# Joined high/low moving operand for the transposed projections, with permuted matmul columns and a separate add after evacuation

A Trainium2 kernel in Tile, reviewed for correctness before it was run.

## The reference

~~~python
import math
import jax, jax.numpy as jnp
from jax import lax
import numpy as np
D_MODEL = 1024
BATCH = 1
SEQ = 256
DEPTH = 2
D_FF = 2816
D_MIX = D_MODEL
HEAD_DIM = 64
A_HEADS = 4
A_DIM = A_HEADS * HEAD_DIM
CHUNK = 128
B_GROUPS = 4
B_DIM = B_GROUPS * HEAD_DIM
B_CONV = 3
C_HEADS = 8
C_DIM = C_HEADS * HEAD_DIM
C_CONV = 4
RG_C = 8.0
IN_COLS = 2 * A_DIM + 3 * B_DIM + 2 * C_DIM
ALPHA = (2.0 * DEPTH) ** 0.25
BETA = (8.0 * DEPTH) ** -0.25
LN_EPS = 1e-5
kernel_name = "hybrid_sgu_shortconv_rglru_macaron_deepnorm"
def layer_norm(x, g, b):
    xf = x.astype(jnp.float32)
    mu = jnp.mean(xf, axis=-1, keepdims=True)
    xc = xf - mu
    var = jnp.mean(xc * xc, axis=-1, keepdims=True)
    y = xc * lax.rsqrt(var + LN_EPS) * g.astype(jnp.float32) + b.astype(jnp.float32)
    return y.astype(x.dtype)
def swiglu(x, w_gate, w_up, w_down):
    return (jax.nn.silu(x @ w_gate) * (x @ w_up)) @ w_down
def causal_dwconv(x, w):
    k_width = w.shape[0]
    s = x.shape[1]
    xp = jnp.pad(x, ((0, 0), (k_width - 1, 0), (0, 0)))
    y = xp[:, 0:s] * w[0]
    for k in range(1, k_width):
        y = y + xp[:, k:k + s] * w[k]
    return y
def mixer_spatial_gating(z, ln_g, ln_b, w_s, b_s):
    z = jax.nn.gelu(z)
    u, v = jnp.split(z, 2, axis=-1)
    v = layer_norm(v, ln_g, ln_b)
    bsz, s, _ = v.shape
    vc = v.reshape(bsz, s // CHUNK, CHUNK, A_HEADS, HEAD_DIM)
    mask = jnp.tril(jnp.ones((CHUNK, CHUNK), dtype=bool))
    w = jnp.where(mask[None], w_s, jnp.zeros_like(w_s))
    mixed = jnp.einsum('hts,bnshd->bnthd', w, vc) + b_s.T[None, None, :, :, None]
    return u * mixed.reshape(bsz, s, A_DIM)
def mixer_short_conv(z, conv_w):
    b_gate, c_gate, xin = jnp.split(z, 3, axis=-1)
    return b_gate * causal_dwconv(c_gate * xin, conv_w)
def _lru_combine(left, right):
    a1, b1 = left
    a2, b2 = right
    return a1 * a2, a2 * b1 + b2
def mixer_rglru(z, conv_w, conv_b, w_a, b_a, w_i, b_i, lam):
    gate, xr = jnp.split(z, 2, axis=-1)
    xr = causal_dwconv(xr, conv_w) + conv_b
    bsz, s, _ = xr.shape
    xh = xr.reshape(bsz, s, C_HEADS, HEAD_DIM)
    r = jax.nn.sigmoid(jnp.einsum('bshd,hde->bshe', xh, w_a) + b_a).reshape(bsz, s, C_DIM)
    i = jax.nn.sigmoid(jnp.einsum('bshd,hde->bshe', xh, w_i) + b_i).reshape(bsz, s, C_DIM)
    log_a = -RG_C * r.astype(jnp.float32) * jax.nn.softplus(-lam.astype(jnp.float32))
    a = jnp.exp(log_a)
    mult = jnp.sqrt(jnp.maximum(1.0 - jnp.exp(2.0 * log_a), 0.0))
    bx = mult * (i * xr).astype(jnp.float32)
    _, h = lax.associative_scan(_lru_combine, (a, bx), axis=1)
    return jax.nn.gelu(gate) * h.astype(gate.dtype)
def setup_inputs(seed: int = 0) -> dict:
    key = jax.random.key(seed)
    ks = jax.random.split(key, 24)
    def nrm(k, shape, fan_in, scale=1.0):
        return jax.random.normal(k, shape, jnp.float32) * (scale * fan_in ** -0.5)
    x = jax.random.normal(ks[0], (BATCH, SEQ, D_MODEL), jnp.float32)
    ln_g = 1.0 + 0.02 * jax.random.normal(ks[1], (DEPTH, 3, D_MODEL), jnp.float32)
    ln_b = 0.02 * jax.random.normal(ks[2], (DEPTH, 3, D_MODEL), jnp.float32)
    ffn_w_gate = nrm(ks[3], (DEPTH, 2, D_MODEL, D_FF), D_MODEL)
    ffn_w_up = nrm(ks[4], (DEPTH, 2, D_MODEL, D_FF), D_MODEL)
    ffn_w_down = nrm(ks[5], (DEPTH, 2, D_FF, D_MODEL), D_FF, BETA)
    w_in = nrm(ks[6], (DEPTH, D_MODEL, IN_COLS), D_MODEL)
    sgu_ln_g = 1.0 + 0.02 * jax.random.normal(ks[7], (DEPTH, A_DIM), jnp.float32)
    sgu_ln_b = 0.02 * jax.random.normal(ks[8], (DEPTH, A_DIM), jnp.float32)
    sgu_w = nrm(ks[9], (DEPTH, A_HEADS, CHUNK, CHUNK), CHUNK)
    sgu_b = 1.0 + 0.02 * jax.random.normal(ks[10], (DEPTH, A_HEADS, CHUNK), jnp.float32)
    sconv_w = nrm(ks[11], (DEPTH, B_CONV, B_DIM), B_CONV)
    rg_conv_w = nrm(ks[12], (DEPTH, C_CONV, C_DIM), C_CONV)
    rg_conv_b = 0.02 * jax.random.normal(ks[13], (DEPTH, C_DIM), jnp.float32)
    rg_w_a = nrm(ks[14], (DEPTH, C_HEADS, HEAD_DIM, HEAD_DIM), HEAD_DIM)
    rg_b_a = 0.02 * jax.random.normal(ks[15], (DEPTH, C_HEADS, HEAD_DIM), jnp.float32)
    rg_w_i = nrm(ks[16], (DEPTH, C_HEADS, HEAD_DIM, HEAD_DIM), HEAD_DIM)
    rg_b_i = 0.02 * jax.random.normal(ks[17], (DEPTH, C_HEADS, HEAD_DIM), jnp.float32)
    u = jax.random.uniform(ks[18], (DEPTH, C_DIM), jnp.float32, minval=0.9, maxval=0.999)
    a0 = u ** (1.0 / RG_C)
    rg_lambda = jnp.log(a0) - jnp.log1p(-a0)
    w_out = nrm(ks[19], (DEPTH, D_MIX, D_MODEL), D_MIX, BETA)
    return {"x": x, "ln_g": ln_g, "ln_b": ln_b, "ffn_w_gate": ffn_w_gate, "ffn_w_up": ffn_w_up,
            "ffn_w_down": ffn_w_down, "w_in": w_in, "sgu_ln_g": sgu_ln_g, "sgu_ln_b": sgu_ln_b,
            "sgu_w": sgu_w, "sgu_b": sgu_b, "sconv_w": sconv_w, "rg_conv_w": rg_conv_w,
            "rg_conv_b": rg_conv_b, "rg_w_a": rg_w_a, "rg_b_a": rg_b_a, "rg_w_i": rg_w_i,
            "rg_b_i": rg_b_i, "rg_lambda": rg_lambda, "w_out": w_out}
def reference(x, ln_g, ln_b, ffn_w_gate, ffn_w_up, ffn_w_down, w_in, sgu_ln_g, sgu_ln_b,
              sgu_w, sgu_b, sconv_w, rg_conv_w, rg_conv_b, rg_w_a, rg_b_a, rg_w_i, rg_b_i,
              rg_lambda, w_out):
    split_a = 2 * A_DIM
    split_b = split_a + 3 * B_DIM
    for l in range(DEPTH):
        f = swiglu(x, ffn_w_gate[l, 0], ffn_w_up[l, 0], ffn_w_down[l, 0])
        x = layer_norm(ALPHA * x + 0.5 * f, ln_g[l, 0], ln_b[l, 0])
        z = x @ w_in[l]
        z_a = z[..., :split_a]
        z_b = z[..., split_a:split_b]
        z_c = z[..., split_b:]
        y_a = mixer_spatial_gating(z_a, sgu_ln_g[l], sgu_ln_b[l], sgu_w[l], sgu_b[l])
        y_b = mixer_short_conv(z_b, sconv_w[l])
        y_c = mixer_rglru(z_c, rg_conv_w[l], rg_conv_b[l], rg_w_a[l], rg_b_a[l],
                          rg_w_i[l], rg_b_i[l], rg_lambda[l])
        y = jnp.concatenate([y_a, y_b, y_c], axis=-1) @ w_out[l]
        x = layer_norm(ALPHA * x + y, ln_g[l, 1], ln_b[l, 1])
        f = swiglu(x, ffn_w_gate[l, 1], ffn_w_up[l, 1], ffn_w_down[l, 1])
        x = layer_norm(ALPHA * x + 0.5 * f, ln_g[l, 2], ln_b[l, 2])
    return x
_first_inputs = setup_inputs
def setup_inputs(seed=0):
    import zlib
    import numpy as np
    out = dict(_first_inputs(seed))
    spreads = {}
    factors = {'sgu_ln_g': 8.0,
     'sgu_ln_b': 8.0,
     'sgu_b': 8.0,
     'rg_conv_b': 2.99,
     'rg_b_a': 8.0,
     'rg_b_i': 8.0}
    for name, (base, spread) in spreads.items():
        noise = np.random.default_rng([zlib.crc32(name.encode()), seed]).standard_normal(out[name].shape)
        drawn = base * np.exp(spread * noise) if base else spread * noise
        out[name] = __import__('jax').numpy.asarray(drawn.astype(out[name].dtype))
    for name, factor in factors.items():
        out[name] = (out[name] * factor).astype(out[name].dtype)
    return out
_narrow_inputs = setup_inputs
def setup_inputs(seed=0):
    out = dict(_narrow_inputs(seed))
    wider = {'sgu_ln_g': 5.19, 'sgu_ln_b': 5.38, 'sgu_b': 3.69, 'rg_b_a': 12.0, 'rg_b_i': 6.35}
    for name, times in wider.items():
        mean = out[name].mean()
        out[name] = (mean + times * (out[name] - mean)).astype(out[name].dtype)
    return out
_drawn_inputs = setup_inputs
def setup_inputs(seed=0):
    import zlib
    import numpy as np
    out = dict(_drawn_inputs(seed))
    spreads = {}
    factors = {}
    for name, (base, spread) in spreads.items():
        noise = np.random.default_rng([zlib.crc32(name.encode()), seed]).standard_normal(out[name].shape)
        drawn = base * np.exp(spread * noise) if base else spread * noise
        out[name] = __import__('jax').numpy.asarray(drawn.astype(out[name].dtype))
    for name, factor in factors.items():
        out[name] = (out[name] * factor).astype(out[name].dtype)
    return out
~~~

## The kernel before

This version passed the check below.

~~~python
import contextlib
import math
import numpy as np
import concourse.bass as bass
import concourse.tile as tile
from concourse import mybir
from concourse.masks import make_identity
F32 = mybir.dt.float32
F32R = mybir.dt.float32r
AF = mybir.ActivationFunctionType
ALU = mybir.AluOpType
PSUM = bass.MemoryType.PSUM
P = 128
D = 1024
S = 256
L = 2
DFF = 2816
KD = D // P
NF = DFF // P
ALPHA = (2.0 * L) ** 0.25
EPS = 1e-5
RING = 12
RAW = 6
LINE = 64
OFF_X = 0
OFF_W = 16
OFF_H = 28
RUN, RUNS = 4, 4
TAIL = 6
TR0, TR1 = 4, 6
TAIL_OUT = 6
WARM = 4
C_UV = 0
C_B = 512
C_C = 768
C_X = 1024
C_GATE = 1280
C_XR = 1792
MIX_ORDER = ("xr0", "g2", "xr1", "g3", "xr2", "xr3", "c0", "x0", "c1", "x1", "b0", "b1")
MIX_BASE = {"xr": C_XR, "g": C_GATE, "c": C_C, "x": C_X, "b": C_B}
OUT_ROWS = (0, 1, 4, 5, 6, 7, 2, 3)
PW = 0
PB = 16
PBA = 20
PBI = 24
PLAM = 28
PS = 32
NPRM = 38
def ffn_units(layer, i):
    if layer == 0 and i == 0:
        head = [("first", 0, 256)]
    else:
        head = [("nat", 0, 256), ("nat", 256, 128), ("T", 384, 128)]
    done = sum(n for _, _, n in head)
    return head + [("T", c, 256) for c in range(done, DFF, 256)]
class Buf:
    count = 0
    def __init__(self, name, shape, dtype=F32, grain=64, psum=False, phase=None, root=None, off=None):
        self.off = off
        self.name, self.shape, self.dtype = name, tuple(shape), dtype
        self.psum, self.phase, self.grain = psum, phase, grain
        self.root = root or self
        n = math.prod(self.shape)
        if root is None:
            self.tile = None
            self.base = Buf.count
            Buf.count += -(-n // grain)
        self.index = np.arange(n).reshape(self.shape) // grain + self.root.base
        self.memo = {}
    def allocate(self, pool):
        if self.off is None:
            self.tile = pool.tile([P, *self.shape], self.dtype, name=self.name)
            return
        n, o = math.prod(self.shape), self.off % 8
        t = pool.tile([P, n + 8], self.dtype, name=self.name)[:, o:o + n]
        self.tile = t.rearrange("p (a b) -> p a b", b=self.shape[1])
        pool.tile([P, LINE - 8], F32, name=self.name + "_fill")
    def alias(self, shape):
        return Buf(self.name, shape, self.dtype, self.grain, self.psum, self.phase, self.root)
    def __getitem__(self, idx):
        if not isinstance(idx, tuple):
            idx = (idx,)
        key = str(idx)
        if key not in self.memo:
            self.memo[key] = View(self, idx)
        return self.memo[key]
    @property
    def all(self):
        return self[(slice(None),) * len(self.shape)]
    def ap(self):
        t = self.root.tile
        if self.shape == self.root.shape:
            return t
        flat = t
        if len(self.root.shape) > 1:
            names = "abcd"[:len(self.root.shape)]
            flat = t.rearrange(f"p {' '.join(names)} -> p ({' '.join(names)})")
        if len(self.shape) == 1:
            return flat
        names = "abcd"[:len(self.shape)]
        return flat.rearrange(f"p ({' '.join(names)}) -> p {' '.join(names)}",
                              **{n: s for n, s in zip(names[1:], self.shape[1:])})
class View:
    def __init__(self, buf, idx):
        self.buf, self.idx = buf, idx
        sel = buf.index[idx]
        self.n = sel.size
        self.cells = frozenset(np.unique(sel).tolist())
        if buf.phase is not None:
            self.open = frozenset([buf.phase])
        else:
            self.open = frozenset()
        self.psum = buf.psum
    def ap(self, dtype=None):
        a = self.buf.ap()[(slice(None),) + self.idx]
        return a if dtype is None else a.bitcast(dtype)
class Op:
    __slots__ = ("eng", "cost", "fn", "succ", "npred", "ready", "late", "n", "tail", "ideal")
class Program:
    LAT = 140.0
    def __init__(self):
        self.ops = []
        self.writer, self.readers = {}, {}
    def add(self, eng, cost, reads, writes, fn, tail=0.0, after=()):
        o = Op()
        o.eng, o.cost, o.fn, o.tail = eng, cost, fn, tail
        o.succ, o.npred, o.ready, o.n = {}, 0, 0.0, len(self.ops)
        preds = {}
        def dep(p, lat):
            if p is not o:
                preds[p.n] = max(preds.get(p.n, 0.0), lat)
        r, w = set(), set()
        for v in reads:
            r |= v.cells | v.open if isinstance(v, View) else v
        for v in writes:
            if isinstance(v, View):
                w |= v.cells
                r |= v.open
            else:
                w |= v
        for c in r:
            p = self.writer.get(c)
            if p is not None:
                dep(p, self.lat(p, o) + p.tail)
            self.readers.setdefault(c, []).append(o)
        for c in w:
            p = self.writer.get(c)
            if p is not None:
                dep(p, self.lat(p, o) + p.tail)
            for p in self.readers.get(c, ()):
                dep(p, self.lat(p, o) if p.eng != o.eng else 0.0)
            self.writer[c] = o
            self.readers[c] = []
        for p in after:
            dep(p, 0.0)
        for n, lat in preds.items():
            self.ops[n].succ[o.n] = lat
            o.npred += 1
        self.ops.append(o)
        return o
    def lat(self, p, o):
        if p.eng == o.eng:
            return 0.0 if p.eng in "TX" else 130.0
        if "X" in (p.eng, o.eng):
            return 0.0
        return 200.0 if p.eng == "T" else self.LAT
    def issue(self):
        ops = self.ops
        t = 5000.0
        for o in ops:
            o.late = math.inf
            o.ideal = None
            if o.eng == "T":
                o.late = o.ideal = t
                t += o.cost
        for o in reversed(ops):
            for s, lat in o.succ.items():
                o.late = min(o.late, ops[s].late - lat - o.cost)
            if o.late == math.inf:
                o.late = t
        engines = sorted({o.eng for o in ops})
        free = {e: 0.0 for e in engines}
        avail = {e: [] for e in engines}
        slip = 0.0
        for o in ops:
            if o.npred == 0:
                avail[o.eng].append(o)
        left = len(ops)
        def choose(e):
            a = avail[e]
            if not a:
                return None
            t = free[e]
            if e in "ST":
                z = min(a, key=lambda o: (max(o.ready, t), o.n))
                return max(z.ready, t), z
            y = min(a, key=lambda o: (o.late, o.n))
            if y.ready <= t:
                return t, y
            now = [o for o in a if o.ready <= t]
            lim = max(y.ready, y.late + slip)
            fit = [o for o in now if t + o.cost <= lim]
            if fit:
                return t, min(fit, key=lambda o: (o.late, o.n))
            z = min(a, key=lambda o: (max(o.ready, t), o.late, o.n))
            if now:
                z = y
            return max(z.ready, t), z
        while left:
            best = None
            for e in engines:
                c = choose(e)
                if c and (best is None or c[0] < best[0]):
                    best = c
            start, o = best
            avail[o.eng].remove(o)
            end = start + o.cost
            free[o.eng] = end
            if o.ideal is not None:
                slip = max(0.0, start - o.ideal)
            o.fn()
            for s, lat in o.succ.items():
                q = ops[s]
                q.ready = max(q.ready, end + lat)
                q.npred -= 1
                if q.npred == 0:
                    avail[q.eng].append(q)
            left -= 1
        self.end = max(free.values())
def build(tc, a):
    nc = tc.nc
    V, A, G, T = nc.vector, nc.scalar, nc.gpsimd, nc.tensor
    nblk = a["w"].shape[0]
    st = contextlib.ExitStack()
    pr = Program()
    def ap(v, dtype=None):
        return v.ap(dtype) if isinstance(v, View) else v
    def views(*vs):
        return [v for v in vs if isinstance(v, View)]
    def act(out, in_, func, scale=1.0, bias=0.0):
        ptrs = len(views(scale, bias))
        cost = in_.n / 1.2 + (50 if in_.psum else 92) + 93 * ptrs
        pr.add("A", cost, views(in_, scale, bias), [out], lambda: A.activation(
            out=ap(out), in_=ap(in_), func=func, scale=ap(scale), bias=ap(bias)))
    def tt(out, in0, in1, op, eng="V", as32=False, cost=None):
        cost = cost or out.n / 0.96 + 69
        e = V if eng == "V" else G
        pr.add(eng, cost, [in0, in1], [out], lambda: e.tensor_tensor(
            out=ap(out), in0=ap(in0), in1=ap(in1, F32 if as32 else None), op=op))
    def ts(out, in0, s1, s2, op0, op1=None):
        fast = 0.96 if in0.psum else 1.92
        cost = in0.n / fast + 69 + 50 * len(views(s1, s2))
        kw = {} if op1 is None else {"op1": op1}
        pr.add("V", cost, views(in0, s1, s2), [out], lambda: V.tensor_scalar(
            out=ap(out), in0=ap(in0), scalar1=ap(s1), scalar2=ap(s2), op0=op0, **kw))
    def stt(out, in0, s, in1, op0, op1):
        cost = out.n / 0.96 + 69 + 60 * len(views(s))
        pr.add("V", cost, views(in0, s, in1), [out], lambda: V.scalar_tensor_tensor(
            out=ap(out), in0=ap(in0), scalar=ap(s), in1=ap(in1), op0=op0, op1=op1))
    def copy(out, in_):
        act(out, in_, AF.Copy)
    def split(out_h, out_l, src):
        copy(out_h, src)
        tt(out_l, src, out_h, ALU.subtract, as32=True)
    def walk(x):
        return x.rearrange("p (a b c) -> p b a c", b=RUNS, c=RUN)
    def mm(out, lhsT, rhs, start, stop, cost=None, runs=None):
        cost = cost or out.n / 2.4 + 2.3
        def go():
            x = ap(rhs) if runs is None else walk(ap(rhs))[:, runs]
            T.matmul(out=ap(out), lhsT=ap(lhsT), rhs=x, start=start, stop=stop)
        pr.add("T", cost, [lhsT, rhs], [out], go)
    def transpose(out, in_):
        pr.add("T", 109.0, [in_, ident.all], [out], lambda: T.transpose(
            out=ap(out), in_=ap(in_), identity=ap(ident.all)))
    def dma(out, src, eng="S", after=()):
        e = nc.sync if eng == "S" else G
        n = out.n * P * 4 / 360.0 if isinstance(out, View) else 0.0
        pr.add("S", n, [], [out], lambda: e.dma_start(out=ap(out), in_=src), tail=2000.0, after=after)
    cbufs, opened = [], {}
    def buf(name, shape, dtype=F32, pool=None, **kw):
        b = Buf(name, shape, dtype, phase=opened.get(pool), **kw)
        (cbufs if pool is None else phases[pool]).append(b)
        return b
    phases = {}
    stack = []
    def phase(name):
        cell = ("phase", name)
        phases[name] = []
        prev = [c for n, c in opened.items()]
        opened[name] = cell
        def go():
            if stack:
                stack.pop().close()
            s = contextlib.ExitStack()
            p = s.enter_context(tc.tile_pool(name=name, bufs=1))
            for b in sorted(phases[name], key=lambda b: b.off is None):
                b.allocate(p)
            stack.append(s)
        pr.add("X", 0.0, [], [frozenset([cell, *prev[-1:]])], go)
    xTh = buf("xTh", (KD, S), F32R, off=OFF_X)
    xTl = buf("xTl", (KD, S), F32R, off=OFF_X)
    xn = [buf(f"xn{h}", (D,)) for h in range(2)]
    ident = buf("ident", (P,), grain=P)
    prm = buf("prm", (L, NPRM), grain=L * NPRM)
    der = buf("der", (L, 12), grain=12)
    mhalf = buf("mhalf", (1,))
    quarter = buf("quarter", (1,))
    gB = buf("gB", (D,), grain=512)
    bB = buf("bB", (D,), grain=512)
    raw = [buf(f"raw{i}", (D,), grain=256) for i in range(RAW)]
    wh = [buf(f"wh{i}", (D,), F32R, grain=256) for i in range(RING)]
    wl = [buf(f"wl{i}", (D,), F32R, grain=256) for i in range(RING)]
    st_b = [buf(f"st{i}", (3, 6), grain=6) for i in range(2)]
    mv_b = [buf(f"mv{i}", (2,)) for i in range(2)]
    ve_b = [buf(f"ve{i}", (1,)) for i in range(2)]
    rs_b = [buf(f"rs{i}", (1,)) for i in range(2)]
    sp_b = [buf(f"sp{i}", (4,)) for i in range(6)]
    banks = [buf(f"bank{i}", (512,), psum=True, grain=512) for i in range(8)]
    bank_fifo = list(banks)
    def bank(*shape):
        b = bank_fifo.pop(0)
        return b.alias(shape) if shape else b
    def unbank(b):
        bank_fifo.append(b.root)
    pos = {"blk": 0}
    loaded = {"n": 0}
    def stream(upto, part=None):
        assert upto <= pos["blk"] + RING
        while loaded["n"] < min(upto, nblk):
            i = loaded["n"]
            r, h, l = raw[i % RAW], wh[i % RING], wl[i % RING]
            sl = slice(0, D) if part is None else slice(part * 512, part * 512 + 512)
            dma(r[sl], a["w"][i][:, sl])
            split(h[sl], l[sl], r[sl])
            if part == 0:
                return
            loaded["n"] += 1
    def take(n):
        b = pos["blk"]
        pos["blk"] += n
        stream(pos["blk"])
        return list(range(b, b + n))
    ALL = slice(0, RUNS)
    def mm_nat(acc, lh, ll, h, l, start, stop, runs=ALL):
        mm(acc, lh, h, start, False, runs=runs)
        mm(acc, lh, l, False, False, runs=runs)
        mm(acc, ll, h, False, stop, runs=runs)
    def mm_T(out, h, l, k):
        mm(out, h, xTh[k, :], k == 0, False)
        mm(out, h, xTl[k, :], False, False)
        mm(out, l, xTh[k, :], False, k == KD - 1)
    def nat_step(acc, blks, k, h):
        per = KD // len(blks)
        n = D // per
        i = blks[k // per] % RING
        o = (k % per) * n
        hs = slice(h * P, (h + 1) * P)
        mm_nat(acc[:n], xTh[k, hs], xTl[k, hs], wh[i][o:o + n], wl[i][o:o + n], k == 0, k == KD - 1)
    def sub_T(out, blk):
        i = blk % RING
        for k in range(KD):
            ks = slice(k * P, (k + 1) * P)
            mm_T(out, wh[i][ks], wl[i][ks], k)
    def rstd_of(var, eps, j):
        ts(ve_b[j].all, var, eps, None, ALU.add)
        tt(rs_b[j].all, ve_b[j].all, mhalf.all, ALU.pow, eng="G", cost=460.0)
        return rs_b[j].all
    class LN:
        def __init__(self, h, accs, scale, eps, last):
            self.h, self.accs, self.scale, self.eps, self.last = h, accs, scale, eps, last
        def stats(self, c):
            acc, cs = self.accs[c]
            x = xn[self.h][cs]
            stt(x, x, self.scale, acc[:x.n], ALU.mult, ALU.add)
            unbank(acc)
            s = st_b[self.h][c, :]
            pr.add("V", x.n / 0.96 + 69, [x], [s], lambda: V.bn_stats(out=ap(s), in_=ap(x)))
        def finish(self):
            h = self.h
            mv, s = mv_b[h], st_b[h][:len(self.accs), :]
            pr.add("V", 80.0, [s], [mv.all], lambda: V.bn_aggr(out=ap(mv.all), in_=ap(s)))
            rs = rstd_of(mv[1:2], self.eps, h)
            for _, cs in self.accs:
                x = xn[h][cs]
                stt(x, x, mv[0:1], gB[cs], ALU.subtract, ALU.mult)
                stt(x, x, rs, bB[cs], ALU.mult, ALU.add)
                if self.last:
                    o = a["out"][h * P:(h + 1) * P, cs]
                    pr.add("S", 50.0, [x], [], lambda o=o, x=x: nc.sync.dma_start(out=o, in_=ap(x)))
        def trans(self, c):
            t = bank(4, P)
            for k in range(4):
                kk = c * 4 + k
                transpose(t[k, :], xn[self.h][kk * P:(kk + 1) * P])
            hs = slice(self.h * P, (self.h + 1) * P)
            ks = slice(c * 4, (c + 1) * 4)
            split(xTh[ks, hs], xTl[ks, hs], t.all)
            unbank(t)
    def load_gb(layer, n, after=()):
        dma(gB.all, a["ln_g"][layer, n].partition_broadcast(P), after=after)
        dma(bB.all, a["ln_b"][layer, n].partition_broadcast(P), after=after)
    def down(lh, ll, n, tail, scale, eps, last, nxt):
        halves = [slice(0, 512), slice(512, D)]
        cols = [halves, [slice(0, 512), slice(512, 768), slice(768, D)] if last else halves]
        accs = [[(bank(), cs) for cs in cols[h]] for h in range(2)]
        blks = []
        def step(f, h, c):
            hs = slice(h * P, (h + 1) * P)
            acc, cs = accs[h][c]
            i = blks[f] % RING
            at, per = cs.start // 512 * 512, 512 // RUNS
            ws = slice(at, at + 512)
            runs = slice((cs.start - at) // per, (cs.stop - at) // per)
            mm_nat(acc[:cs.stop - cs.start], lh[f, hs], ll[f, hs], wh[i][ws], wl[i][ws], f == 0, f == n - 1, runs)
        for f in range(n - tail):
            blks += take(1)
            for h in range(2):
                for c in range(len(cols[h])):
                    step(f, h, c)
        ln0 = LN(0, accs[0], scale, eps, last)
        blks += take(tail)
        for c in range(2):
            for f in range(n - tail, n):
                step(f, 0, c)
            ln0.stats(c)
        ln0.finish()
        ln1 = LN(1, accs[1], scale, eps, last)
        end = tail if last else 2
        for j, f in enumerate(range(n - tail, n - end)):
            for c in range(len(cols[1])):
                step(f, 1, c)
            if not last and j >= tail - 4:
                ln0.trans(j - (tail - 4))
        for c in range(len(cols[1])):
            for f in range(n - end, n):
                step(f, 1, c)
            ln1.stats(c)
        ln1.finish()
        if nxt:
            load_gb(*nxt)
        return ln1
    def ffn(layer, i, ln_prev, nxt, mid=None):
        units = ffn_units(layer, i)
        nat = [u for u in units if u[0] == "nat"]
        last = layer == L - 1 and i == 1
        name = f"f{layer}{i}"
        phase(name)
        hTh = buf("hTh", (NF, S), F32R, name, off=OFF_H)
        hTl = buf("hTl", (NF, S), F32R, name, off=OFF_H)
        th = buf("th", (2, S), F32, name)
        hh = buf("hh", (2, S), F32, name)
        thn = buf("thn", (S,), F32, name) if nat else None
        todo = []
        ublk = [take(n // 64) for _, _, n in nat]
        for h in range(2):
            for j, (_, c0, n) in enumerate(nat):
                acc = bank()
                for k in range(KD):
                    at = (j * KD + k, h)
                    if at in ((TR0, 0), (TR1, 0)):
                        ln_prev.trans(0 if at[0] == TR0 else 1)
                    nat_step(acc, ublk[j], k, h)
                act(thn[:n], acc[:n], AF.Tanh, scale=0.5)
                stt(thn[:n], thn[:n], 1.0, acc[:n], ALU.add, ALU.mult)
                hn = buf(f"hn{j}{h}", (n,), F32, name)
                tt(hn.all, thn[:n], acc[n:2 * n], ALU.mult)
                unbank(acc)
                todo.append((c0 // P, n // P, h, hn))
        def hT(f, n, h, hn):
            t = bank(4, P)
            for j in range(n):
                transpose(t[j, :], hn[j * P:(j + 1) * P])
            hs = slice(h * P, (h + 1) * P)
            split(hTh[f:f + n, hs], hTl[f:f + n, hs], t[0:n, :])
            unbank(t)
        for j, (kind, c0, n) in enumerate(units):
            if kind == "nat":
                continue
            f, m = c0 // P, n // P
            if kind == "first":
                first_unit(take(4), th, hh, hTh, hTl)
                continue
            b = take(2 * m)
            pg, pu = bank(2, S), bank(2, S)
            for q in range(m):
                sub_T(pg[q, :], b[q])
            act(th[:m, :], pg[:m, :], AF.Tanh, scale=0.5)
            stt(th[:m, :], th[:m, :], 1.0, pg[:m, :], ALU.add, ALU.mult)
            unbank(pg)
            for _ in range(2):
                if todo:
                    hT(*todo.pop(0))
            for q in range(m):
                sub_T(pu[q, :], b[m + q])
            tt(hh[:m, :], th[:m, :], pu[:m, :], ALU.mult)
            unbank(pu)
            split(hTh[f:f + m, :], hTl[f:f + m, :], hh[:m, :])
            if mid and j == 3:
                mid()
        return down(hTh, hTl, NF, TAIL, 4.0 * ALPHA, 16.0 * EPS, last, nxt)
    def first_unit(b, th, hh, hTh, hTl):
        accs = [bank() for _ in range(4)]
        for k in range(KD):
            i = b[k // 2] % RING
            for j in range(4):
                cs = slice((k % 2) * 512 + j * P, (k % 2) * 512 + (j + 1) * P)
                out = accs[j][:S]
                mm_T(out, wh[i][cs], wl[i][cs], k)
        for j in range(2):
            pg, pu = accs[j], accs[2 + j]
            act(th[j, :], pg[:S], AF.Tanh, scale=0.5)
            stt(th[j, :], th[j, :], 1.0, pg[:S], ALU.add, ALU.mult)
            tt(hh[j, :], th[j, :], pu[:S], ALU.mult)
            split(hTh[j, :], hTl[j, :], hh[j, :])
        for b in accs:
            unbank(b)
    def mixer(layer, ln_prev, nxt):
        name = f"m{layer}"
        phase(name)
        def mbuf(n, *shape, dtype=F32, **kw):
            return buf(n, shape, dtype, name, **kw)
        wT = mbuf("wT", 4, P)
        wa = mbuf("wa", 4, P)
        wi = mbuf("wi", 4, P)
        sg = mbuf("sg", S)
        sb = mbuf("sb", S)
        bs = mbuf("bs", 4)
        yTh = mbuf("yTh", KD, S, dtype=F32R, off=OFF_H)
        yTl = mbuf("yTl", KD, S, dtype=F32R, off=OFF_H)
        un = [mbuf(f"un{h}", S) for h in range(2)]
        vn = mbuf("vn", 2, S, grain=S)
        gT = mbuf("gT", 4, S)
        xr = mbuf("xr", 4, S)
        ra = mbuf("ra", 4, S)
        ib = mbuf("ib", 4, S)
        e2 = mbuf("e2", 4, S)
        cc = mbuf("cc", 2, S)
        cy = mbuf("cy", 2, S)
        gn = e2.alias((4, 256))
        vst = [mbuf(f"vst{h}", 6) for h in range(2)]
        vmv = [mbuf(f"vmv{h}", 2) for h in range(2)]
        def pc(o):
            return prm[layer, o:o + 1]
        def dc(o):
            return der[layer, o:o + 1]
        def v_norm(h):
            v, s, m = vn[h, :], vst[h].all, vmv[h]
            pr.add("V", 340.0, [v], [s], lambda: V.bn_stats(out=ap(s), in_=ap(v)))
            pr.add("V", 75.0, [s], [m.all], lambda: V.bn_aggr(out=ap(m.all), in_=ap(s)))
            rs = rstd_of(m[1:2], EPS, h)
            stt(v, v, m[0:1], sg.all, ALU.subtract, ALU.mult)
            stt(v, v, rs, sb.all, ALU.mult, ALU.add)
        buv, bgt = take(4), take(2)
        dma(sg.all, a["sgu_g"][layer].partition_broadcast(P))
        dma(sb.all, a["sgu_b"][layer].partition_broadcast(P))
        dma(wT.all, a["sgu_wT"][layer])
        dma(bs.all, a["sgu_bT"][layer])
        dma(wa.all, a["rg_wa"][layer])
        dma(wi.all, a["rg_wi"][layer])
        for h in range(2):
            acc = bank()
            for k in range(KD):
                if h == 0 and k in (TR0, TR1):
                    ln_prev.trans(0 if k == TR0 else 1)
                nat_step(acc, buv, k, h)
            act(vn[h, :], acc[S:], AF.Gelu_apprx_tanh)
            act(un[h].all, acc[:S], AF.Gelu_apprx_tanh)
            unbank(acc)
            acc = bank()
            for k in range(KD):
                if h == 0 and KD + k in (TR0, TR1):
                    ln_prev.trans(0 if KD + k == TR0 else 1)
                nat_step(acc, bgt, k, h)
            act(gn[h, :], acc[:S], AF.Gelu_apprx_tanh)
            unbank(acc)
            v_norm(h)
        gate = [pr.ops[-1]]
        for hd in range(4):
            pr.add("G", 240.0, [wT[hd, :]], [wT[hd, :]], lambda hd=hd: G.affine_select(
                out=ap(wT[hd, :]), in_=ap(wT[hd, :]), pattern=[[1, P]],
                compare_op=ALU.is_ge, fill=0.0, base=0, channel_multiplier=-1), after=gate)
        def gate_T(h):
            t = bank(4, P)
            for k in range(2):
                transpose(t[k, :], gn[h, k * P:(k + 1) * P])
            copy(gT[0:2, h * P:(h + 1) * P], t[0:2, :])
            unbank(t)
        def col():
            b = bank()
            sub_T(b[:S], take(1)[0])
            return b
        def g_sub(k):
            b = col()
            act(gT[k, :], b[:S], AF.Gelu_apprx_tanh)
            unbank(b)
        def xr_sub(k):
            b = col()
            act(xr[k, :], b[:S], AF.Identity, scale=pc(PW + k * 4 + 3), bias=pc(PB + k))
            for j in range(1, 4):
                stt(xr[k, j:], b[:S - j], pc(PW + k * 4 + 3 - j), xr[k, j:], ALU.mult, ALU.add)
            unbank(b)
        def ri_sub(k):
            b = bank(2, S)
            mm(b[0, :], wa[k, :], xr[k, :], True, True, 430.0)
            mm(b[1, :], wi[k, :], xr[k, :], True, True, 430.0)
            r, i, e = ra[k, :], ib[k, :], e2[k, :]
            act(r, b[0, :], AF.Tanh, scale=0.5, bias=dc(k))
            act(i, b[1, :], AF.Tanh, scale=0.5, bias=dc(4 + k))
            unbank(b)
            act(r, r, AF.Exp, scale=dc(8 + k), bias=dc(8 + k))
            ts(r, r, 1.0, None, ALU.min)
            act(e, r, AF.Square)
            stt(i, i, 1.0, xr[k, :], ALU.add, ALU.mult)
        def rg_scan(ks):
            for k in ks:
                tt(ib[k, :], ib[k, :], e2[k, :], ALU.mult)
                pr.add("V", 336.0, [ra[k, :], ib[k, :]], [xr[k, :]], lambda k=k: V.tensor_tensor_scan(
                    out=ap(xr[k, :]), data0=ap(ra[k, :]), data1=ap(ib[k, :]), initial=0.0,
                    op0=ALU.mult, op1=ALU.add))
                tt(ra[k, :], xr[k, :], gT[k, :], ALU.mult)
            ks = slice(ks[0], ks[-1] + 1)
            ys = slice(2 + ks.start, 2 + ks.stop)
            split(yTh[ys, :], yTl[ys, :], ra[ks, :])
        def c_sub(k):
            b = col()
            copy(cc[k, :], b[:S])
            unbank(b)
        def x_sub(k):
            b = col()
            tt(cc[k, :], cc[k, :], b[:S], ALU.mult)
            unbank(b)
            act(cy[k, :], cc[k, :], AF.Copy, scale=pc(PS + k * 3 + 2))
            for j in range(1, 3):
                stt(cy[k, j:], cc[k, :S - j], pc(PS + k * 3 + 2 - j), cy[k, j:], ALU.mult, ALU.add)
        def b_sub(k):
            b = col()
            tt(cc[k, :], cy[k, :], b[:S], ALU.mult)
            unbank(b)
            split(yTh[6 + k, :], yTl[6 + k, :], cc[k, :])
        def sgu():
            b = bank(4, 2, 64)
            for hd in range(4):
                mm(b[hd, :, :], wT[hd, :], vn[:, hd * 64:(hd + 1) * 64], True, True, 230.0)
            for h in range(2):
                for hd in range(4):
                    u = un[h][hd * 64:(hd + 1) * 64]
                    stt(u, b[hd, h, :], bs[hd:hd + 1], u, ALU.add, ALU.mult)
            unbank(b)
        def ya_T(h):
            t = bank(4, P)
            for j in range(2):
                transpose(t[j, :], un[h][j * P:(j + 1) * P])
            hs = slice(h * P, (h + 1) * P)
            split(yTh[0:2, hs], yTl[0:2, hs], t[0:2, :])
            unbank(t)
        xr_sub(0)
        g_sub(2)
        xr_sub(1)
        gate_T(0)
        gate_T(1)
        g_sub(3)
        ri_sub(0)
        xr_sub(2)
        ri_sub(1)
        xr_sub(3)
        c_sub(0)
        ri_sub(2)
        x_sub(0)
        ri_sub(3)
        act(e2.all, e2.all, AF.Sqrt, scale=-0.25, bias=quarter.all)
        sgu()
        c_sub(1)
        ya_T(0)
        ya_T(1)
        x_sub(1)
        rg_scan((0, 1))
        rg_scan((2, 3))
        b_sub(0)
        b_sub(1)
        return down(yTh, yTl, KD, TAIL_OUT, ALPHA, EPS, False, nxt)
    def derive():
        for l in range(L):
            ts(der[l, 0:8], prm[l, PBA:PBA + 8], 0.5, None, ALU.mult)
            z = prm[l, PLAM:PLAM + 4]
            m, e, s, s2, q, w = [b.all for b in sp_b]
            ts(m, z, -1.0, None, ALU.mult)
            tt(e, m, z, ALU.min)
            act(e, e, AF.Exp)
            ts(w, e, 2.0, None, ALU.add)
            pr.add("V", 75.0, [w], [w], lambda w=w: V.reciprocal(out=ap(w), in_=ap(w)))
            tt(s, e, w, ALU.mult)
            tt(s2, s, s, ALU.mult)
            ts(q, s2, 1.0 / 17, 1.0 / 15, ALU.mult, ALU.add)
            for n in (13, 11, 9, 7, 5, 3, 1):
                tt(q, q, s2, ALU.mult)
                ts(q, q, 1.0 / n, None, ALU.add)
            tt(q, q, s, ALU.mult)
            ts(m, m, 0.0, -4.0, ALU.max, ALU.mult)
            stt(der[l, 8:12], q, -8.0, m, ALU.mult, ALU.add)
    phase("x0")
    x0t = buf("x0t", (KD, S), F32, "x0")
    pr.add("G", 300.0, [], [mhalf.all], lambda: G.memset(ap(mhalf.all), -0.5))
    pr.add("G", 300.0, [], [quarter.all], lambda: G.memset(ap(quarter.all), 0.25))
    def mk_ident():
        G.memset(ap(ident.all), 0.0)
        make_identity(nc, ap(ident.all))
    pr.add("G", 1000.0, [], [ident.all], mk_ident)
    zero = buf("zero", (S,), F32, "x0", grain=S)
    pr.add("V", 100.0, [], [zero.all], lambda: V.memset(ap(zero.all), 0.0))
    b = bank()
    for _ in range(WARM):
        mm(b[:S], zero[:P], zero.all, True, True, 850.0)
    unbank(b)
    for k in range(KD):
        dma(x0t[k, :], a["xT"][:, k, :])
        split(xTh[k, :], xTl[k, :], x0t[k, :])
        stream(k // 2 + 1, part=k % 2)
    stream(RING)
    gate = [pr.ops[-1]]
    dma(prm.all, a["prm"], after=gate)
    for h in range(2):
        dma(xn[h].all, a["x"][h * P:(h + 1) * P, :], after=gate)
    load_gb(0, 0, after=gate)
    ln = None
    for layer in range(L):
        ln = ffn(layer, 0, ln, (layer, 1), derive if layer == 0 else None)
        ln = mixer(layer, ln, (layer, 2))
        ln = ffn(layer, 1, ln, (layer + 1, 0) if layer + 1 < L else None)
    with st:
        cpool = st.enter_context(tc.tile_pool(name="const", bufs=1))
        ppool = st.enter_context(tc.tile_pool(name="psum", bufs=1, space=PSUM))
        small = [b for b in cbufs if not b.psum and math.prod(b.shape) % LINE]
        for b in cbufs:
            if b.psum:
                b.allocate(ppool)
            elif b not in small:
                if b is wh[0]:
                    cpool.tile([P, OFF_W], F32, name="skew")
                b.allocate(cpool)
        for b in small:
            b.allocate(cpool)
        taken = OFF_W + sum(-(-math.prod(b.shape) // 8) * 8 for b in small)
        cpool.tile([P, (OFF_H // 8 * 8 - taken) % LINE], F32, name="fill")
        with tc.manual_schedule():
            pr.issue()
            while stack:
                stack.pop().close()
def pack_weights(w_gate, w_up, w_down, w_in, w_out):
    blocks = []
    def walked(w, n):
        v = w.reshape(*w.shape[:-1], -1, RUNS, n // (RUNS * RUN), RUN)
        return np.swapaxes(v, -3, -2).reshape(w.shape)
    def nat(w, stationary=False):
        n = w.shape[1]
        w = w if stationary else walked(w, n)
        blocks.append(w.reshape(n // P, D // n, P, n).transpose(0, 2, 1, 3).reshape(-1, P, D))
    def sub(w):
        blocks.append(w.reshape(KD, P, P).transpose(1, 0, 2).reshape(1, P, D))
    def ffn(l, i):
        for kind, c0, n in ffn_units(l, i):
            wg, wu = w_gate[l, i][:, c0:c0 + n], w_up[l, i][:, c0:c0 + n]
            if kind == "T":
                for w in (wg, wu):
                    for j in range(0, n, P):
                        sub(w[:, j:j + P])
            else:
                nat(np.concatenate([wg, wu], axis=1), kind == "first")
        blocks.append(walked(w_down[l, i], 512).reshape(NF, P, D))
    for l in range(L):
        ffn(l, 0)
        nat(w_in[l][:, C_UV:C_UV + 512])
        nat(w_in[l][:, C_GATE:C_GATE + 256])
        for n in MIX_ORDER:
            c = MIX_BASE[n[:-1]] + 128 * int(n[-1])
            sub(w_in[l][:, c:c + 128])
        blocks.append(walked(w_out[l], 512).reshape(KD, P, D)[list(OUT_ROWS)])
        ffn(l, 1)
    return np.ascontiguousarray(np.concatenate(blocks))
def kernel(**inputs):
    import concourse.bacc as bacc
    from concourse.bass_utils import run_bass_kernel_spmd
    v = {k: np.ascontiguousarray(x) for k, x in inputs.items()}
    x = v["x"].reshape(S, D)
    def diag(w):
        o = np.zeros((L, P, 4, P), w.dtype)
        for h in range(8):
            s = slice(64 * (h % 2), 64 * (h % 2) + 64)
            o[:, s, h // 2, s] = w[:, h]
        return o
    def chan(w, n):
        return np.moveaxis(w.reshape(*w.shape[:-1], n, P), -1, -2)
    prm = np.concatenate([
        np.moveaxis(chan(v["rg_conv_w"], 4), 1, 3).reshape(L, P, 16),
        chan(v["rg_conv_b"], 4),
        chan(v["rg_b_a"].reshape(L, 512), 4),
        chan(v["rg_b_i"].reshape(L, 512), 4),
        chan(v["rg_lambda"], 4),
        np.moveaxis(chan(v["sconv_w"], 2), 1, 3).reshape(L, P, 6),
    ], axis=2)
    arrays = {
        "w": pack_weights(v["ffn_w_gate"], v["ffn_w_up"], v["ffn_w_down"], v["w_in"], v["w_out"]),
        "x": x,
        "xT": np.ascontiguousarray(x.T.reshape(KD, P, S).transpose(1, 0, 2)),
        "ln_g": v["ln_g"],
        "ln_b": v["ln_b"],
        "sgu_g": v["sgu_ln_g"],
        "sgu_b": v["sgu_ln_b"],
        "sgu_wT": np.ascontiguousarray(v["sgu_w"].transpose(0, 3, 1, 2)),
        "sgu_bT": np.ascontiguousarray(v["sgu_b"].transpose(0, 2, 1)),
        "rg_wa": diag(v["rg_w_a"]),
        "rg_wi": diag(v["rg_w_i"]),
        "prm": np.ascontiguousarray(prm.transpose(1, 0, 2)),
    }
    nc = bacc.Bacc("TRN2", target_bir_lowering=False, num_devices=1)
    aps = {n: nc.dram_tensor(n, x_.shape, mybir.dt.from_np(x_.dtype), kind="ExternalInput").ap()
           for n, x_ in arrays.items()}
    aps["out"] = nc.dram_tensor("out", (S, D), F32, kind="ExternalOutput").ap()
    with tile.TileContext(nc) as tc:
        build(tc, aps)
    r = run_bass_kernel_spmd(nc, [arrays], core_ids=[0])
    return r.results[0]["out"].reshape(1, S, D)
~~~

## The change

The transposed activations' high and low halves now sit side by side in one tile, `xT`. One 512-column matmul therefore multiplies a weight block's high part by both halves, replacing two 256-column matmuls. The high and low products land in the two halves of one PSUM bank and are summed afterwards on ScalarE and VectorE. Moving and output columns are walked in the same strided order, and `OFF_X` moves the tile to a different place within its SBUF line.

~~~diff
--- before.py
+++ after.py
@@ -21,9 +21,9 @@
 EPS = 1e-5
 RING = 12
 RAW = 6
 LINE = 64
-OFF_X = 0
+OFF_X = 4
 OFF_W = 16
 OFF_H = 28
 RUN, RUNS = 4, 4
 TAIL = 6
@@ -72,9 +72,11 @@
             self.tile = pool.tile([P, *self.shape], self.dtype, name=self.name)
             return
         n, o = math.prod(self.shape), self.off % 8
         t = pool.tile([P, n + 8], self.dtype, name=self.name)[:, o:o + n]
-        self.tile = t.rearrange("p (a b) -> p a b", b=self.shape[1])
+        names = "abc"[:len(self.shape)]
+        self.tile = t.rearrange(f"p ({' '.join(names)}) -> p {' '.join(names)}",
+                                **{c: m for c, m in zip(names[1:], self.shape[1:])})
         pool.tile([P, LINE - 8], F32, name=self.name + "_fill")
     def alias(self, shape):
         return Buf(self.name, shape, self.dtype, self.grain, self.psum, self.phase, self.root)
     def __getitem__(self, idx):
@@ -263,13 +265,16 @@
         copy(out_h, src)
         tt(out_l, src, out_h, ALU.subtract, as32=True)
     def walk(x):
         return x.rearrange("p (a b c) -> p b a c", b=RUNS, c=RUN)
-    def mm(out, lhsT, rhs, start, stop, cost=None, runs=None):
-        cost = cost or out.n / 2.4 + 2.3
+    def mm(out, lhsT, rhs, start, stop, cost=None, runs=None, both=False):
+        cost = cost or (out.n + 16) / 2.4
         def go():
-            x = ap(rhs) if runs is None else walk(ap(rhs))[:, runs]
-            T.matmul(out=ap(out), lhsT=ap(lhsT), rhs=x, start=start, stop=stop)
+            o, x = ap(out), ap(rhs)
+            if runs is not None:
+                x = walk(x)[:, runs]
+                o = walk(o) if both else o
+            T.matmul(out=o, lhsT=ap(lhsT), rhs=x, start=start, stop=stop)
         pr.add("T", cost, [lhsT, rhs], [out], go)
     def transpose(out, in_):
         pr.add("T", 109.0, [in_, ident.all], [out], lambda: T.transpose(
             out=ap(out), in_=ap(in_), identity=ap(ident.all)))
@@ -297,10 +302,10 @@
             for b in sorted(phases[name], key=lambda b: b.off is None):
                 b.allocate(p)
             stack.append(s)
         pr.add("X", 0.0, [], [frozenset([cell, *prev[-1:]])], go)
-    xTh = buf("xTh", (KD, S), F32R, off=OFF_X)
-    xTl = buf("xTl", (KD, S), F32R, off=OFF_X)
+    xT = buf("xT", (KD, 2, S), F32R, off=OFF_X)
+    xTb = xT.alias((KD, 2 * S))
     xn = [buf(f"xn{h}", (D,)) for h in range(2)]
     ident = buf("ident", (P,), grain=P)
     prm = buf("prm", (L, NPRM), grain=L * NPRM)
     der = buf("der", (L, 12), grain=12)
@@ -346,23 +351,35 @@
         mm(acc, lh, h, start, False, runs=runs)
         mm(acc, lh, l, False, False, runs=runs)
         mm(acc, ll, h, False, stop, runs=runs)
     def mm_T(out, h, l, k):
-        mm(out, h, xTh[k, :], k == 0, False)
-        mm(out, h, xTl[k, :], False, False)
-        mm(out, l, xTh[k, :], False, k == KD - 1)
+        mm(out, h, xT[k, 0, :], k == 0, False, runs=ALL, both=True)
+        mm(out, h, xT[k, 1, :], False, False, runs=ALL, both=True)
+        mm(out, l, xT[k, 0, :], False, k == KD - 1, runs=ALL, both=True)
+    def mm_TT(b, h, l, k):
+        def joined(stop):
+            mm(b.all, h, xTb[k, :], k == 0, stop, runs=ALL, both=True)
+        if k < KD - 1:
+            joined(False)
+        mm(b[:S], l, xT[k, 0, :], False, False, runs=ALL, both=True)
+        if k == KD - 1:
+            joined(True)
+    def total(out, b):
+        copy(out, b[S:])
+        tt(out, b[:S], out, ALU.add)
+        unbank(b)
     def nat_step(acc, blks, k, h):
         per = KD // len(blks)
         n = D // per
         i = blks[k // per] % RING
         o = (k % per) * n
         hs = slice(h * P, (h + 1) * P)
-        mm_nat(acc[:n], xTh[k, hs], xTl[k, hs], wh[i][o:o + n], wl[i][o:o + n], k == 0, k == KD - 1)
-    def sub_T(out, blk):
+        mm_nat(acc[:n], xT[k, 0, hs], xT[k, 1, hs], wh[i][o:o + n], wl[i][o:o + n], k == 0, k == KD - 1)
+    def sub_T(out, blk, step=mm_T):
         i = blk % RING
         for k in range(KD):
             ks = slice(k * P, (k + 1) * P)
-            mm_T(out, wh[i][ks], wl[i][ks], k)
+            step(out, wh[i][ks], wl[i][ks], k)
     def rstd_of(var, eps, j):
         ts(ve_b[j].all, var, eps, None, ALU.add)
         tt(rs_b[j].all, ve_b[j].all, mhalf.all, ALU.pow, eng="G", cost=460.0)
         return rs_b[j].all
@@ -394,9 +411,9 @@
                 kk = c * 4 + k
                 transpose(t[k, :], xn[self.h][kk * P:(kk + 1) * P])
             hs = slice(self.h * P, (self.h + 1) * P)
             ks = slice(c * 4, (c + 1) * 4)
-            split(xTh[ks, hs], xTl[ks, hs], t.all)
+            split(xT[ks, 0, hs], xT[ks, 1, hs], t.all)
             unbank(t)
     def load_gb(layer, n, after=()):
         dma(gB.all, a["ln_g"][layer, n].partition_broadcast(P), after=after)
         dma(bB.all, a["ln_b"][layer, n].partition_broadcast(P), after=after)
@@ -481,21 +498,22 @@
             if kind == "first":
                 first_unit(take(4), th, hh, hTh, hTl)
                 continue
             b = take(2 * m)
-            pg, pu = bank(2, S), bank(2, S)
             for q in range(m):
-                sub_T(pg[q, :], b[q])
-            act(th[:m, :], pg[:m, :], AF.Tanh, scale=0.5)
-            stt(th[:m, :], th[:m, :], 1.0, pg[:m, :], ALU.add, ALU.mult)
-            unbank(pg)
+                pg = bank()
+                sub_T(pg, b[q], mm_TT)
+                total(hh[q, :], pg)
+            act(th[:m, :], hh[:m, :], AF.Tanh, scale=0.5)
+            stt(th[:m, :], th[:m, :], 1.0, hh[:m, :], ALU.add, ALU.mult)
             for _ in range(2):
                 if todo:
                     hT(*todo.pop(0))
             for q in range(m):
-                sub_T(pu[q, :], b[m + q])
-            tt(hh[:m, :], th[:m, :], pu[:m, :], ALU.mult)
-            unbank(pu)
+                pu = bank()
+                sub_T(pu, b[m + q], mm_TT)
+                total(hh[q, :], pu)
+            tt(hh[:m, :], th[:m, :], hh[:m, :], ALU.mult)
             split(hTh[f:f + m, :], hTl[f:f + m, :], hh[:m, :])
             if mid and j == 3:
                 mid()
         return down(hTh, hTl, NF, TAIL, 4.0 * ALPHA, 16.0 * EPS, last, nxt)
@@ -504,18 +522,16 @@
         for k in range(KD):
             i = b[k // 2] % RING
             for j in range(4):
                 cs = slice((k % 2) * 512 + j * P, (k % 2) * 512 + (j + 1) * P)
-                out = accs[j][:S]
-                mm_T(out, wh[i][cs], wl[i][cs], k)
+                mm_TT(accs[j], wh[i][cs], wl[i][cs], k)
         for j in range(2):
-            pg, pu = accs[j], accs[2 + j]
-            act(th[j, :], pg[:S], AF.Tanh, scale=0.5)
-            stt(th[j, :], th[j, :], 1.0, pg[:S], ALU.add, ALU.mult)
-            tt(hh[j, :], th[j, :], pu[:S], ALU.mult)
+            total(hh[j, :], accs[j])
+            act(th[j, :], hh[j, :], AF.Tanh, scale=0.5)
+            stt(th[j, :], th[j, :], 1.0, hh[j, :], ALU.add, ALU.mult)
+            total(hh[j, :], accs[2 + j])
+            tt(hh[j, :], th[j, :], hh[j, :], ALU.mult)
             split(hTh[j, :], hTl[j, :], hh[j, :])
-        for b in accs:
-            unbank(b)
     def mixer(layer, ln_prev, nxt):
         name = f"m{layer}"
         phase(name)
         def mbuf(n, *shape, dtype=F32, **kw):
@@ -536,8 +552,9 @@
         ib = mbuf("ib", 4, S)
         e2 = mbuf("e2", 4, S)
         cc = mbuf("cc", 2, S)
         cy = mbuf("cy", 2, S)
+        low = mbuf("low", S)
         gn = e2.alias((4, 256))
         vst = [mbuf(f"vst{h}", 6) for h in range(2)]
         vmv = [mbuf(f"vmv{h}", 2) for h in range(2)]
         def pc(o):
@@ -587,9 +604,11 @@
             copy(gT[0:2, h * P:(h + 1) * P], t[0:2, :])
             unbank(t)
         def col():
             b = bank()
-            sub_T(b[:S], take(1)[0])
+            sub_T(b, take(1)[0], mm_TT)
+            copy(low.all, b[S:])
+            tt(b[:S], b[:S], low.all, ALU.add)
             return b
         def g_sub(k):
             b = col()
             act(gT[k, :], b[:S], AF.Gelu_apprx_tanh)
@@ -713,9 +732,9 @@
         mm(b[:S], zero[:P], zero.all, True, True, 850.0)
     unbank(b)
     for k in range(KD):
         dma(x0t[k, :], a["xT"][:, k, :])
-        split(xTh[k, :], xTl[k, :], x0t[k, :])
+        split(xT[k, 0, :], xT[k, 1, :], x0t[k, :])
         stream(k // 2 + 1, part=k % 2)
     stream(RING)
     gate = [pr.ops[-1]]
     dma(prm.all, a["prm"], after=gate)
~~~

## The check

The check is the build for the chip, then a run in the instruction-level simulator with its race detector on. The run must end, and the outputs must be finite and agree with the reference within bounds. The ways it can end:

A. it passes
B. a data race: two accesses to the same memory (SBUF, PSUM or DRAM) that nothing orders, a PSUM bank conflict among them
C. a semaphore race: a wait that different increments can meet, or an increment or clear that is not ordered with a wait and can change what the wait sees
D. deadlock or hang: instructions wait on each other for ever, whether the build finds the cycle, the simulator stops, or the run times out
E. NaN or inf turns up in an output or on the way
F. wrong values: finite, but they differ from the reference by more than the check allows
G. a read of memory that was never written or still holds another tile's data, or an access out of bounds
H. the build refuses the kernel: no space, an operand or instruction that the hardware rules do not allow, or a check of the builder such as low-precision accumulation
I. the chip stops the program with an error

## The review, before the run

**SBUF space.** This place deserves the least trust. `low = mbuf("low", S)` adds 256 floats to the mixer phase, which was already the largest.
- Constants in floats: `xT` 4104+56=4160, `xn` 2048, `ident` 128, `gB`/`bB` 2048, `raw` 6144, `wh`/`wl` 24576, skew 16, small tiles 264 when padded to 8. The sum is 39384. Two separate tiles made it 39448 before.
- Mixer: 13480 before, 13736 now. The total is 53120 floats, or 212480 bytes.
- The Trainium skill's SBUF page gives 224 KiB less 16 KiB of descriptor scratch, which is 212992 bytes, so 512 bytes remain. The earlier version left 1280. A few small constants kept outside the pools should fit.
- The FFN phase keeps its 13440 floats and its total shrinks by 64.
- `4160 % 64` is 0, so the `skew` and `fill` arithmetic still puts the phase pools at 24 modulo 64.

**PSUM accumulation in `mm_TT`.**
- At k=0, `joined` issues `start=True` over all 512 columns, before any matmul on `b[:S]`, so every column's bit is cleared and then set.
- For k=1..6 both matmuls accumulate.
- At k=7 the low-weight matmul goes first and `joined(True)` closes the group over the whole bank. Its `start` is `k == 0`, hence False.
- Each bank holds one group. `first_unit` interleaves four groups in four different banks.
- `issue` may reorder T operations by readiness. A bank is one dependency cell (`grain=512`), and the write-after-write edge keeps order within a bank.

**Column order.** `walk` maps "(a b c)" to "b a c". With `both=True` the same permutation applies to output and moving operand, so column j lands at j. At 512 columns the free dims are 4×32×4, at 256 they are 4×16×4. `mm_nat` already used a three-dim walked moving operand. The output stays inside one 2 KiB bank. Weight blocks from `sub` and the "first" unit are stationary and need no repacking.

**The alias `xTb`.** `ap` flattens "p a b c -> p (a b c)", which is contiguous, then splits with b=512. This multi-dim-root branch was not reached by earlier aliases, but the pattern is well formed. `index` uses the root's base and grain, so `xTb[k, :]` covers the cells of `xT[k, 0, :]` and `xT[k, 1, :]`. A matmul therefore depends on both writes of `split`. The slice 4:4100 lies inside a 4104-wide tile. The 16-byte start is element-aligned and was already used for `hTh`.

**`total`.** ScalarE copies `b[S:]` to `out`. VectorE then reads `b[:S]` and `out`, so the RAW on `out` orders the two engines and they do not touch the bank together. VectorE takes one PSUM input and one SBUF input, and the in-place output is an exact overlap.

**`hh` reuse.** The gate value is read by the Tanh and by `stt`. The up product's copy into `hh[q, :]` is a WAR against both, recorded in `readers`. The final `tt` and `split` follow. The factor-of-two scaling is unchanged.

**`col` and `low`.** Successive columns share `low`. The next ScalarE copy waits for the previous VectorE add through the WAR edge. The add writes fp32 back to `b[:S]`, and consumers read the same bank cell. The next owner starts with `start=True`, so VectorE-written data does not leak.

**Bank fifo.** `total` returns its bank. `first_unit` returns all four through four calls. `col` callers still call `unbank`. The peak is four or five accumulators in `down`.

**Deadlock.** Instructions are emitted in one topological order, and any coarser tracking on the joined `xT` tile only adds waits backwards in that order.

**Phase lifetime.** Views of `low` carry the mixer's phase cell, so the pool closes only after their last use.

**Numerics.** The same three products are summed in fp32 with different grouping.

Chances: A 0.85, B 0.02, C 0.01, D 0.01, E 0.01, F 0.02, G 0.01, H 0.06, I 0.01.

Forecast: A

## The result

The version passed the check. It also gave the right result on a Trainium2 chip.

## Which parts matter

Each of these was run through the same check:

- the change without its part at lines 25 to 76 (from `OFF_X = 0`) of the kernel before: was refused by the build ("IndexError: too many indices for AP: access pattern is 3-dimensional, but 4 were indexed /   line 221, in issue: o.fn() /   line 244, in <lambda>: out=ap(out), in_=ap(in_), func=func, scale=ap(scale), bias=ap(bias)))")

## Why

**The ablated part.** One run decides one question. Without the change at lines 25 to 76 the build stopped with "IndexError: too many indices for AP: access pattern is 3-dimensional, but 4 were indexed".

The old line, `t.rearrange("p (a b) -> p a b", b=self.shape[1])`, has only two free dims. For shape `(KD, 2, S)` it gives [P, 2048, 2]. `View.ap` then applies a slice plus the three indices of `xT[k, 0, :]`. The new `names = "abc"[:len(self.shape)]` gives [P, 8, 2, 256]. That part also held `OFF_X = 4`, whose effect is not isolated; the alternative offset with the new rearrange is not run. The slice 4:4100 fits the 4104-wide tile.

**Space.** The mixer phase gains `low`, 256 floats. Counted from the shapes, constants are 39384 floats and the mixer 13736, so 212480 bytes per partition. The limit the review took is 212992 bytes. The build accepted it, so the thin margin was enough. By the same count, a second `low` of 1024 bytes would not fit (not run).

**Accumulation order in `mm_TT`.** `joined` carries `k == 0` as its start and covers all 512 columns. At k = 0 it is issued before the matmul on `b[:S]`.
- If the `b[:S]` matmul came first at k = 0, on the chip the later start would discard its product, a wrong value there (not run).
- At k = 7 the order is reversed, so the matmul carrying `stop` is the last one and covers the whole bank.
- Each bank that `mm_TT` fills holds one group, and the four groups of `first_unit` use four banks. The Trainium skill's PSUM page says that a start clears the bits of the whole bank over the quadrants written, so two groups open at once in one bank and quadrant would have been the danger.

**Column order.** With `both=True`, `walk` permutes the moving operand and the output alike, so column j lands in column j. Walking only the moving operand would permute the output, because `xT` is not stored walked as the natural-layout weights are (not run). The blocks from `sub` and the "first" unit are stationary and need no walk.

**Alias.** `xTb` merges the last two dims of a contiguous tile. Its `index` starts at the root's base with the root's grain, so `xTb[k, :]` covers the cells of both halves. The matmul is therefore emitted after both writes of `split`.

**Reading a bank from two engines.** In `total`, ScalarE's `copy(out, b[S:])` writes the `out` that VectorE's `tt(out, b[:S], out, ALU.add)` reads. The read-after-write keeps the two bank reads apart. `col` does the same through `low`, and its add is written back before any consumer reads `b[:S]`. A copy of each half by a different engine, with no shared result, would lack that read-after-write edge and rest on Tile's serialization of same-bank pairs within a tensor (not run).

**Reuse of `hh` and `low`.** `hh` holds the gate value, then the up value. The second `copy` comes after Tanh and `stt`, which are its recorded readers. `low` is rewritten only after the previous column's add.

**Numbers.** The same three products are summed: (h·xh + l·xh) in one half and h·xl in the other. Only the grouping and order of the fp32 sums changed.

The runs do not isolate any of the later points. They show that the whole passes.

## On a chip

The Trainium skill's PSUM page says that two engines on one bank and quadrant at once raise an error on the chip and can spoil the data; here the copy-then-add chain in the code orders them. The reported right result on a Trainium2 chip closes the question of values for that run. Whether the joined matmuls are faster rests on nothing shown.

## The review in hindsight

The forecast was A, and the version passed. The riskiest step was the space count, which gave 212480 bytes against 212992. The review called it the place of least trust, and the accepted build confirms that it fits. The remark that "A few small constants kept outside the pools should fit" was a guess rather than a count, and only the build settled it.

Two steps on which correctness rests, by reading and not by an isolating run, were the accumulation order ("At k=0, `joined` issues `start=True` over all 512 columns, before any matmul on `b[:S]`") and the paired permutation ("the same permutation applies to output and moving operand").

One real gap is that the review gave the rewritten rearrange in `allocate` no check of its own. It confirmed the slice bounds but did not say that the old two-dim form cannot hold `(KD, 2, S)`. The run without that part shows that the new `xT` depends on it. The review also did not notice that `mm_T` has no remaining caller: `sub_T` is always given `mm_TT`, and `first_unit` calls `mm_TT` directly.

## What to carry to other kernels

When a buffer gains a dimension, check every helper that builds its access pattern from the shape; here the build refused the change when the old two-dim rearrange was kept. When matmuls of different widths accumulate into one PSUM bank, check that the first one issued carries the start flag and that no later one does while a sum there is open, because a start clears the bits of the whole bank over the quadrants written. When one bank is evacuated by two engines, look for what keeps their reads apart, such as a data dependency, as here, or Tile's serialization of same-bank pairs within a tensor.
